# A change to a kernel

A Trainium2 kernel in raw Bass. Each change is traced through the code before it is run; then its result is given, and at the end why.

## The inputs

From the reference program:

~~~python
D_MODEL = 1024
BATCH = 1
SEQ = 1024
DEPTH = 1
ATTN_HEADS = 8
KV_HEADS = 2
HEAD_DIM = 64
ATTN_WIDTH = ATTN_HEADS * HEAD_DIM
KV_WIDTH = KV_HEADS * HEAD_DIM
CONV_CHANNELS = D_MODEL - ATTN_WIDTH
MIX_WIDTH = ATTN_WIDTH + CONV_CHANNELS
IN_WIDTH = ATTN_WIDTH + 2 * KV_WIDTH + 2 * CONV_CHANNELS
CONV_KERNEL = 31
WINDOW = 128
BLOCK = 128
ROPE_THETA = 10000.0
PEER_HEADS = 8
N_KEYS = 128
N_EXPERTS = N_KEYS * N_KEYS
PEER_QDIM = 256
PEER_TOPK = 16
PEER_BLOCK = 128
EPS = 1e-6
NEG = -1e30
kernel_name = "hymba_conformer_swa_peer_block"
_drawn_inputs = setup_inputs
def setup_inputs(seed: int = 0) -> dict:
    key = jax.random.key(seed)
    ks = jax.random.split(key, 20)
    f32 = jnp.float32
    L = DEPTH
    def gain(k, n):
        return (1.0 + 0.02 * jax.random.normal(k, (L, n), f32))
    return {
        "x": jax.random.normal(ks[0], (BATCH, SEQ, D_MODEL), f32),
        "norm_mix_g": gain(ks[1], D_MODEL),
        "w_in": jax.random.normal(ks[2], (L, D_MODEL, IN_WIDTH), f32) * D_MODEL ** -0.5,
        "conv_w": jax.random.normal(ks[3], (L, CONV_KERNEL, CONV_CHANNELS), f32) * CONV_KERNEL ** -0.5,
        "conv_b": 0.02 * jax.random.normal(ks[4], (L, CONV_CHANNELS), f32),
        "conv_ln_g": gain(ks[5], CONV_CHANNELS),
        "conv_ln_b": 0.02 * jax.random.normal(ks[6], (L, CONV_CHANNELS), f32),
        "attn_sinks": 0.5 * jax.random.normal(ks[7], (L, ATTN_HEADS), f32),
        "attn_out_g": gain(ks[8], ATTN_WIDTH),
        "conv_out_g": gain(ks[9], CONV_CHANNELS),
        "w_out": jax.random.normal(ks[10], (L, MIX_WIDTH, D_MODEL), f32) * (0.5 * MIX_WIDTH ** -0.5),
        "norm_ffn_g": gain(ks[11], D_MODEL),
        "peer_w_q": jax.random.normal(ks[12], (L, D_MODEL, PEER_HEADS * PEER_QDIM), f32) * D_MODEL ** -0.5,
        "peer_sub_keys": jax.random.normal(ks[13], (L, PEER_HEADS, 2, N_KEYS, PEER_QDIM // 2), f32) * (PEER_QDIM // 2) ** -0.5,
        "peer_u": jax.random.normal(ks[14], (L, N_EXPERTS, D_MODEL), f32) * D_MODEL ** -0.5,
        "peer_v": jax.random.normal(ks[15], (L, N_EXPERTS, D_MODEL), f32) * 0.5,
        "final_norm_g": (1.0 + 0.02 * jax.random.normal(ks[16], (D_MODEL,), f32)),
    }
def setup_inputs(seed=0):
    import zlib
    import numpy as np
    out = dict(_drawn_inputs(seed))
    spreads = {}
    factors = {'conv_ln_b': 2.792,
     'attn_sinks': 8.0,
     'attn_out_g': 2.986,
     'conv_out_g': 2.864,
     'final_norm_g': 2.86}
    for name, (base, spread) in spreads.items():
        noise = np.random.default_rng([zlib.crc32(name.encode()), seed]).standard_normal(out[name].shape)
        drawn = base * np.exp(spread * noise) if base else spread * noise
        out[name] = __import__('jax').numpy.asarray(drawn.astype(out[name].dtype))
    for name, factor in factors.items():
        out[name] = (out[name] * factor).astype(out[name].dtype)
    return out
~~~

## The kernel

This version passes the check below. Parts that the changes do not touch are left out, as marked.

~~~python
from contextlib import ExitStack
import concourse.bass as bass
from concourse import mybir
P = 128
D = 1024
T = 1024
DK = D // P
NT = T // P
HEADS, KVH, HD = 8, 2, 64
GQ = HEADS // KVH
CONV = 512
CC = CONV // P
TAPS = 31
# ... lines 14 to 17 left out
EPS = 1e-6
NEG = -1e30
LOWEST = -3.0e38
HALF = T // 2
HT = HALF // P
SUB = 32
HOT = 8
# ... lines 25 to 33 left out
PT = HT - 1
HSLOTS = 4
# ... lines 36 to 39 left out
NB = NKEY // 4
WIDTH = 4 * P
# ... lines 42 to 55 left out
VALUE_GROUPS = 28
TICKS = GC + 8
SHARES = (3, 3, 3, 3, 9, 2, 2, 2, 3, 3, 3, 3)
GROUP_SHARES = sum(SHARES)
AHEAD = 6
VS = 7
USLOTS = 3
# ... lines 63 to 76 stand in the diff
G_EPS = CW + CC * TAPS
G_PI = G_EPS + 1
G_END = G_PI + 1
F32 = mybir.dt.float32
F32R = mybir.dt.float32r
U32 = mybir.dt.uint32
# ... lines 83 to 85 left out
AX = mybir.AxisListType
# ... lines 87 to 109 left out
def decoder_block(nc, x, xT, w_in, w_out, w_q, keysT, uT, uX, u_tab, v_tab, ffn_g, consts, params, final_g, out):
    gates = nc.dram_tensor("gates", (NG, P, HALF // SUB, GC, SUB), F32, kind="Internal").ap()
    hidden = nc.dram_tensor("hidden", (PT * P, PITCH), F32, kind="Internal").ap()
# ... lines 113 to 118 left out
    early = ExitStack()
    def sb(name, shape, dt=F32, where=ctx):
        return where.enter_context(nc.sbuf_tensor(name, shape, dt))
    def at(offset, name, shape, dt=F32):
        with ExitStack() as there:
            if offset:
                there.enter_context(nc.sbuf_tensor(f"below_{name}", [P, offset // 4], F32))
            return there.enter_context(nc.sbuf_tensor(name, shape, dt))
    def sem(name):
        return ctx.enter_context(nc.semaphore(name))
    with ctx:
        con = sb("con", [P, C_COS])
        par = sb("par", [P, G_END])
        small = sb("small", [P, 64])
        iota2 = sb("iota2", [P, NKEY, 2], BF16)
        acc = sb("acc", [P, NT, D], where=early)
        ident = con[:, C_ID:C_ID + P]
        ones = con[:, C_ONE:C_ONE + P]
        iota = con[:, C_IOTA:C_IOTA + P]
        hnT = sb("hnT", [P, DK, T], where=early)
        rope = sb("rope", [P, 2, T], where=early)
        wide = sb("wide", [P, DK, T], where=early)
        wbuf = sb("wbuf", [P, 4, DK, P], where=early)
        ubuf = sb("ubuf", [P, CC, T + TAPS - 1], where=early)
        tmp = sb("tmp", [P, 2, T], where=early)
        tmp2 = sb("tmp2", [P, T], where=early)
        rb = sb("rb", [P, T], where=early)
# ... lines 146 to 152 stand in the diff
        early.close()
        o_all = acc[:, HT:NT, :].rearrange("p n (e d) -> p (n e) d", e=2)
        HN, MID = 32768, 65536
        wql = at(MID, "wql", [P, 2, DK, P], F32R)
        keys = at(MID + 8192, "keys", [P, HP, NKEY])
        qc = at(MID + 16384, "qc", [P, 2, T])
# ... lines 159 to 161 left out
        xh = [at(MID + 40960, "xh0", [P, DK, HALF], F32R), at(MID + 90592, "xh1", [P, DK, HALF], F32R)]
        xl = [at(MID + 57344, "xl0", [P, DK, HALF], F32R), at(MID + 106976, "xl1", [P, DK, HALF], F32R)]
# ... lines 164 to 208 left out
        ps = ctx.enter_context(nc.psum_tensor("ps", [P, 8, 512], F32))
        def candidate_sums(i):
            st = s16[:, i, :, :].rearrange("p (h s) k -> p h s k", s=2)
            return [(cand[:, :, a0 * TOPK:a0 * TOPK + na * nb].rearrange("p h (a b) -> p h a b", a=na),
                     st[:, :, 0, a0:a0 + na].unsqueeze(3).to_broadcast([P, PH, na, nb]),
                     st[:, :, 1, 0:nb].unsqueeze(2).to_broadcast([P, PH, na, nb]))
# ... lines 215 to 217 left out
        def bank2(b):
            return ps[:, b:b + 2, :].rearrange("p b n -> p (b n)")
        consts_in, rope_in, params_in = sem("consts_in"), sem("rope_in"), sem("params_in")
        xT_in = [sem(f"xT_in{k}") for k in range(DK)]
        x_in = [sem("x_in0"), sem("x_in1")]
        w_in_slot = [sem(f"w_in_slot{k}") for k in range(4)]
        wq_in_slot = [sem(f"wq_in_slot{k}") for k in range(2)]
# ... lines 225 to 234 stand in the diff
        ao_root, ao_rec, ao_scaled, ao_t, ao_mixed, at_ready, at_added = sems(
            "ao_root ao_rec ao_scaled ao_t ao_mixed at_ready at_added")
        wo_ready, h_ready, h_root, h_rec, h_scaled, h_t, hnT_ready = sems(
            "wo_ready h_ready h_root h_rec h_scaled h_t hnT_ready")
        q_ready, q_copied, ks_ready, ks_free, wqh_ready, wql_ready = sems("q_ready q_copied ks_ready ks_free wqh_ready wql_ready")
        xraw_in = [sem(f"xraw_in{r}") for r in range(QB)]
        hx_ready, lx_ready, x_used, h1_ready, h1_free = sems("hx_ready lx_ready x_used h1_ready h1_free")
        hst_out = [sem(f"hst_out{n}") for n in range(HSLOTS)]
        best_ready, exp_ready, sel_ready, selT_ps, selT_ready = sems("best_ready exp_ready sel_ready selT_ps selT_ready")
        ids_ready = sem("ids_ready")
        el_in = [sem(f"el_in{k}") for k in range(VALUES_IN)]
        xt_in, xt_ready, dot_read, dot_done, hlast_out = sems("xt_in xt_ready dot_read dot_done hlast_out")
        u_got = [sem(f"u_got{k}") for k in range(US)]
        act_ready, wA_ready = sems("act_ready wA_ready")
        x_out, x_back = sems("x_out x_back")
        rows_out, rows_in = sem("rows_out"), [sem("rows_in0"), sem("rows_in1")]
        v_got = [sem(f"v_got{k}") for k in range(VS)]
        cb_done, a_done = sems("cb_done a_done")
        hot_eq, hot_plain, hot_scaled, gp_ready, gp_free = sems("hot_eq hot_plain hot_scaled gp_ready gp_free")
        gates_out = [sem("gates_out0"), sem("gates_out1")]
        xh_ready, xl_ready = sem("xh_ready"), sem("xl_ready")
        u_in = [sem(f"u_in{k}") for k in range(2)]
        v_in = [sem(f"v_in{k}") for k in range(GC)]
        g_in = sem("g_in")
        uh_ready, ul_ready, vh_ready, vl_ready = sems("uh_ready ul_ready vh_ready vl_ready")
        hp_ready, gelu_ready, w_ready, wh_ready, wl_ready = sems("hp_ready gelu_ready w_ready wh_ready wl_ready")
        op_ready, op_free = sems("op_ready op_free")
        f_root, f_ready, fg_in = sems("f_root f_ready fg_in")
        f_out = sem("f_out")
# ... lines 264 to 286 stand in the diff
            def load_wq(m):
                if m >= 2:
                    sp.wait_ge(wql_ready, m - 1)
                sp.dma_start(wqbuf[:, m % 2, :, :], w_q[m]).then_inc(wq_in_slot[m % 2], 16)
            def load_x(Q):
                if Q >= QB:
# ... lines 293 to 299 left out
            def store_hidden(B):
                for n in range(PT):
                    e = B * PT + n
                    sp.wait_ge(h1_free, e + 1)
                    dst = hidden[n * P:(n + 1) * P, B * WIDTH:(B + 1) * WIDTH]
                    if B == NB - 1:
                        sp.dma_start(dst, hlast[:, n, :]).then_inc(hlast_out, 16)
                    else:
                        sp.dma_start(dst, hst[:, e % HSLOTS, :]).then_inc(hst_out[e % HSLOTS], 16)
# ... lines 309 to 318 left out
            sp.dma_start(h_rows[:, :, :], acc[:, :, :]).then_inc(rows_out, 16)
            for Q in range(QB, QB + 3):
                load_x(Q)
            for B in range(NB):
# ... lines 323 to 340 left out
                if B == hot_quarter(HT * BLOCKS - 1) // QB + 1:
                    for b in range(2):
                        sp.wait_ge(gates_out[b], 16 * (HALF // SUB // 2))
# ... lines 344 to 347 left out
            def load_rows(half):
                if half == 0:
                    sp.wait_ge(hlast_out, 16 * PT)
                sp.dma_start(acc[:, half * HT:(half + 1) * HT, :],
                             h_rows[:, half * HT:(half + 1) * HT, :]).then_inc(rows_in[half], 16)
# ... lines 353 to 375 left out
            for n in range(NT):
                sp.wait_ge(f_ready, n + 1)
                sp.dma_start(out[n * P:(n + 1) * P, :], acc[:, n, :]).then_inc(f_out, 16)
            sp.wait_ge(f_out, 16 * NT)
        @block.gpsimd
        def _(pool):
            nc.gpsimd.memset(ubuf[:, :, 0:TAPS - 1], 0.0)
# ... lines 383 to 391 stand in the diff
                                        par[:, B_CONV + c:B_CONV + c + 1], ALU.mult, ALU.add)
                for k in range(1, TAPS):
                    nc.gpsimd.tensor_scalar(tap[:, k % 2, :], ubuf[:, c, k:k + T],
                                            par[:, CW + c * TAPS + k:CW + c * TAPS + k + 1], 0.0, ALU.mult, ALU.add)
                    pool.drain()
                    nc.gpsimd.tensor_tensor(y, y, tap[:, k % 2, :], ALU.add)
                pool.drain()
                pool.sem_inc(conv_pool, 1)
            for m in range(HP):
                pool.wait_ge(wqh_ready, m + 1)
                nc.gpsimd.tensor_tensor(wql[:, m % 2, :, :], wqbuf[:, m % 2, :, :], wqh[:, m % 2, :, :].bitcast(F32),
                                        ALU.subtract).then_inc(wql_ready, 1)
            def scale_hot(n):
# ... lines 405 to 408 left out
                nc.gpsimd.tensor_tensor(hot[:, b % ROWS, 1, :, :].rearrange("p (c e) k -> p c e k", e=2),
                                        marks[:, b % RAW, 1, :, :, :].rearrange("p c k e -> p c e k"),
                                        gate.unsqueeze(3).to_broadcast([P, HOT // 2, 2, NKEY]),
                                        ALU.mult).then_inc(hot_scaled, 1)
            def gather_value(q):
# ... lines 414 to 421 left out
                nc.gpsimd.indirect_dma_start(
                    out=hsel[:, n, k:k + 1], out_offset=None, in_=hidden_items,
                    in_offset=bass.IndirectOffsetOnAxis(ap=idsE[:, n, k:k + 1], axis=0)).then_inc(el_in[c % VALUES_IN], 16)
            def gather_dot(k):
# ... lines 426 to 432 left out
                nc.gpsimd.indirect_dma_start(
                    out=uring[k % US][:, :], out_offset=None, in_=u_rows,
                    in_offset=bass.IndirectOffsetOnAxis(ap=idsA[:, 0, k:k + 1], axis=0)).then_inc(u_got[k % US], 16)
            def gather_row(q):
# ... lines 437 to 443 left out
                nc.gpsimd.indirect_dma_start(
                    out=vring[q % VS][:, :], out_offset=None, in_=v_rows,
                    in_offset=bass.IndirectOffsetOnAxis(ap=idsA[:, n, k:k + 1], axis=0)).then_inc(v_got[q % VS], 16)
            pool.sem_inc(hot_scaled, RAW)
# ... lines 448 to 462 left out
            for step in range(NG * TICKS):
# ... lines 464 to 467 left out
                while rows < rows_end or values < values_end:
                    if rows < rows_end:
                        gather_row(rows)
                        rows += 1
                    if values < values_end:
                        gather_value(values)
# ... lines 474 to 520 stand in the diff
                act.drain()
            for s in range(NS + 1):
                if s < NS:
                    probs(s)
                if s:
                    act.wait_ge(pt_ready, s)
# ... lines 527 to 534 stand in the diff
            out_squares(NT - 1)
            nc.scalar.activation(small[:, 8:16], small[:, 0:8], ACT.Sqrt, bias=par[:, G_EPS:G_PI],
                                 scale=1.0 / 512).then_inc(ao_root, 1)
            def scale_out(n):
                nc.scalar.mul(o_all[:, n, :], o_all[:, n, :], small[:, 16 + n:17 + n]).then_inc(ao_scaled, 1)
            act.wait_ge(ao_rec, 1)
# ... lines 541 to 543 left out
            nc.scalar.mul(rb[:, :], bank2(0), 1.0 / CONV).then_inc(ln_stat, 1)
            for n in range(4, NT):
                scale_out(n)
            def squares(c, k, waits):
# ... lines 548 to 550 left out
                nc.scalar.activation(tmp[:, k % 2, :], hnT[:, 4 + c, :], ACT.Square).then_inc(ln_sq, 1)
            for c in range(CC):
                squares(c, c, c + 1)
            act.wait_ge(ln_used, CC)
            nc.scalar.activation(rb[:, :], bank2(0), ACT.Sqrt, bias=par[:, G_EPS:G_PI], scale=1.0 / CONV).then_inc(ln_stat, 1)
            for c in range(CC):
                act.wait_ge(ln_y, CC + c + 1)
# ... lines 558 to 560 left out
                if CC + c >= 2:
                    act.wait_ge(ln_used, CC + c - 1)
                nc.scalar.activation(tmp[:, c % 2, :], y, ACT.Square).then_inc(ln_sq, 1)
            act.wait_ge(ln_used, 2 * CC)
            nc.scalar.activation(rb[:, :], bank2(0), ACT.Sqrt, bias=par[:, G_EPS:G_PI], scale=1.0 / CONV).then_inc(ln_stat, 1)
            def root(n):
# ... lines 567 to 569 left out
                nc.scalar.activation(small[:, 32 + n:33 + n], small[:, 24 + n:25 + n], ACT.Sqrt,
                                     bias=par[:, G_EPS:G_PI], scale=1.0 / D).then_inc(h_root, 1)
# ... lines 572 to 617 left out
            def evict(B, n):
# ... lines 619 to 622 left out
                dst = hlast[:, n, :] if B == NB - 1 else hst[:, e % HSLOTS, :]
# ... lines 624 to 632 left out
            def gather(n):
# ... lines 634 to 637 left out
                for e in range(HQ):
                    t0 = b * HOT % SUB + e * 4
# ... lines 640 to 698 left out
            def group(g, first=False, last=False):
                for c in range(GC):
# ... lines 701 to 708 left out
                    nc.scalar.copy(vh[:, c, :], v_raw[:, c % VR, :]).then_inc(vh_ready, 1)
# ... lines 710 to 712 left out
                    nc.scalar.activation(hg[:, c % 2, :], ps[:, c % 2, :], ACT.Gelu).then_inc(gelu_ready, 1)
                    act.wait_ge(w_ready, n + 1)
                    nc.scalar.copy(wh[:, c, :], hg[:, c % 2, :]).then_inc(wh_ready, 1)
# ... lines 716 to 721 left out
            def final_root(n0, n1):
                nc.scalar.activation(small[:, 8 + n0:8 + n1], small[:, n0:n1], ACT.Sqrt, bias=par[:, G_EPS:G_PI],
                                     scale=1.0 / D).then_inc(f_root, 1)
# ... lines 725 to 730 left out
            for n in range(HT):
                final_squares(n)
            final_root(0, HT)
            for t in range(HT):
                act.wait_ge(op_free, (NG - 1) * 8 + HT + t + 1)
                final_squares(HT + t)
# ... lines 737 to 784 stand in the diff
                mask = con[:, C_MASK0:C_MASK0 + 2 * P] if n == 0 else con[:, C_MASK:C_MASK + 2 * P]
                sink = par[:, SINK + g * GQ:SINK + (g + 1) * GQ]
                dve.wait_ge(sc_ready, s + 1)
# ... lines 788 to 808 stand in the diff
                    o_all[:, n, g * 256:(g + 1) * 256].rearrange("p (j d) -> p j d", j=GQ),
                    ps[:, out_bank(s), 0:256].rearrange("p (j d) -> p j d", j=GQ),
                    att[:, b, 5, :].unsqueeze(2).to_broadcast([P, GQ, HD]), ALU.mult).then_inc(o_done, 1)
            for s in range(NS + 2):
                if s < NS:
# ... lines 814 to 827 stand in the diff
                    hnT[:, 0:4, n * P:(n + 1) * P], ps[:, 2 + n % 2, :].rearrange("p (m t) -> p m t", m=4),
                    par[:, G_ATT:G_ATT + 4].unsqueeze(2).to_broadcast([P, 4, P]), ALU.mult).then_inc(ao_mixed, 1)
            def add_attention(n):
                dve.wait_ge(x_in[n // HT], 16)
                dve.wait_ge(at_ready, n + 1)
                nc.vector.tensor_tensor(acc[:, n, :], acc[:, n, :], bank2(4 + 2 * (n % 2)), ALU.add).then_inc(at_added, 1)
            dve.wait_ge(ao_root, 1)
            nc.vector.reciprocal(small[:, 16:24], small[:, 8:16]).then_inc(ao_rec, 1)
            dve.wait_ge(ln_stat, 1)
            for c in range(CC):
                y = hnT[:, 4 + c, :]
                nc.vector.tensor_tensor(y, y, rb[:, :], ALU.subtract).then_inc(ln_y, 1)
# ... lines 840 to 844 left out
            for c in range(CC):
                y = hnT[:, 4 + c, :]
                nc.vector.tensor_tensor(y, y, rb[:, :], ALU.mult).then_inc(ln_y, 1)
# ... lines 848 to 852 left out
            for c in range(CC):
                y = hnT[:, 4 + c, :]
                nc.vector.scalar_tensor_tensor(out=y, in0=y, scalar=par[:, G_CONV + c:G_CONV + c + 1], in1=rb[:, :],
                                               op0=ALU.mult, op1=ALU.mult).then_inc(ln_y, 1)
            for n in range(3, NT):
                add_attention(n)
            def normed(n):
                dve.wait_ge(h_t, n + 1)
                nc.vector.tensor_tensor(
                    hnT[:, :, n * P:(n + 1) * P], bank2(4 + 2 * (n % 2)).rearrange("p (m t) -> p m t", m=DK),
                    par[:, G_FFN:G_FFN + DK].unsqueeze(2).to_broadcast([P, DK, P]), ALU.mult).then_inc(hnT_ready, 1)
            def low_x(half, k):
                dve.wait_ge(xh_ready, half * DK + k + 1)
# ... lines 866 to 1052 left out
            def dot(k):
                dve.wait_ge(u_got[k % US], 16 * (k // US + 1))
                row = uring[k % US][:, :]
                nc.vector.scalar_tensor_tensor(out=row, in0=row, scalar=1.0, in1=bank2(6), op0=ALU.mult, op1=ALU.mult,
                                               accum_out=hsel[:, 0, k:k + 1]).then_inc(dot_read, 1)
# ... lines 1058 to 1083 left out
            def group(g, last=False):
# ... lines 1085 to 1087 left out
                for c in range(GC):
# ... lines 1089 to 1092 left out
                    nc.vector.tensor_tensor(vl[:, c, :], v_raw[:, c % VR, :], vh[:, c, :].bitcast(F32),
                                            ALU.subtract).then_inc(vl_ready, 1)
# ... lines 1095 to 1097 left out
                    nc.vector.tensor_tensor(hg[:, c % 2, :].rearrange("p (s t) -> p s t", t=SUB),
                                            hg[:, c % 2, :].rearrange("p (s t) -> p s t", t=SUB),
                                            gt[:, :, c, :], ALU.mult).then_inc(w_ready, 1)
                    rows(c)
                    dve.wait_ge(wh_ready, m + 1)
                    nc.vector.tensor_tensor(wl[:, c, :], hg[:, c % 2, :], wh[:, c, :].bitcast(F32),
                                            ALU.subtract).then_inc(wl_ready, 1)
                for k in range(8):
# ... lines 1106 to 1109 left out
                    dst = acc[:, HT + k % HT, (k // HT) * 512:(k // HT + 1) * 512]
                    nc.vector.tensor_tensor(dst, dst, ps[:, 2 + k % 4, :], ALU.add).then_inc(op_free, 1)
# ... lines 1112 to 1114 left out
            def final_tiles(n0, n1, roots):
                dve.wait_ge(f_root, roots)
                nc.vector.reciprocal(small[:, 16 + n0:16 + n1], small[:, 8 + n0:8 + n1])
                dve.drain()
                for n in range(n0, n1):
                    nc.vector.scalar_tensor_tensor(out=acc[:, n, :], in0=acc[:, n, :], scalar=small[:, 16 + n:17 + n],
                                                   in1=fg[:, :], op0=ALU.mult, op1=ALU.mult).then_inc(f_ready, 1)
# ... lines 1122 to 1124 left out
                final_tiles(n, n + 1, n - HT + 2)
        @block.tensor
        def _(pe):
            mm = nc.tensor.matmul
            pe.wait_ge(consts_in, 16)
            def sum_rows(bank, src, k, n):
# ... lines 1131 to 1187 stand in the diff
                pe.wait_ge(p_ready, s + 1)
                if s:
                    pe.wait_ge(pt_copied, s)
                for j in range(2 * GQ):
                    last = nc.tensor.transpose(ps[:, 4 + j // 4, (j % 4) * P:(j % 4 + 1) * P],
                                               sm[:, s % 3, j // 2, (j % 2) * P:(j % 2 + 1) * P], ident)
                last.then_inc(pt_ready, 1)
# ... lines 1195 to 1234 stand in the diff
            def turn_out(n):
                pe.wait_ge(ao_scaled, n + 1)
                if n >= 2:
                    pe.wait_ge(ao_mixed, n - 1)
                for m in range(4):
                    last = nc.tensor.transpose(ps[:, 2 + n % 2, m * P:(m + 1) * P], o_all[:, n, m * P:(m + 1) * P], ident)
                last.then_inc(ao_t, 1)
            def mix(n, bank, m0, ready):
                for hb in range(2):
                    for m in range(m0, m0 + 4):
                        last = mm(ps[:, bank + hb, :], hnT[:, m, n * P:(n + 1) * P],
                                  wide[:, m, hb * 512:(hb + 1) * 512], start=m == m0, stop=m == m0 + 3)
# ... lines 1247 to 1252 left out
            def sum_squares(r):
                for c in range(CC):
                    pe.wait_ge(ln_sq, r * CC + c + 1)
                    sum_rows(0, tmp[:, c % 2, :], c, CC).then_inc(ln_used, 1)
# ... lines 1257 to 1286 left out
            def key_scores(m):
                for half in range(2):
# ... lines 1289 to 1291 left out
                    for n in range(HT):
                        t0 = half * HALF + n * P
# ... lines 1294 to 1333 left out
            def hidden_quarter(Q):
                B, quarter = divmod(Q, QB)
                pe.wait_ge(lx_ready, Q + 1)
                for n in range(PT):
                    e, t0 = B * PT + n, (n + 1) * P
# ... lines 1339 to 1399 left out
def constants():
# ... lines 1401 to 1405 left out
    half = HD // 2
# ... lines 1407 to 1413 left out
    inv = (10000.0 ** (-np.arange(half) / half)).astype(np.float32)
    ang = np.arange(T, dtype=np.float32)[None, :] * inv[:, None]
    con[:, C_COS:C_COS + T] = np.tile(np.cos(ang.astype(np.float64)), (P // half, 1))
    con[:, C_SIN:C_SIN + T] = np.tile(np.sin(ang.astype(np.float64)), (P // half, 1))
    return con
def kernel(**inputs):
    import numpy as np
    import concourse.bacc as bacc
    from concourse.bass_utils import run_bass_kernel_spmd
    a = {k: np.asarray(inputs[k]) for k in _INS}
    def rows(m):
        return m.reshape(m.shape[0] // P, P, -1).transpose(1, 0, 2)
    def cols(v):
        return v.reshape(-1, P).T
    x = a["x"].reshape(T, D)
# ... lines 1429 to 1435 stand in the diff
    uT = a["peer_u"][0].reshape(NKEY, P, DK, P).transpose(0, 3, 2, 1).reshape(NKEY, P, D)
    uX = a["peer_u"][0].reshape(NB, WIDTH, DK, P).transpose(0, 3, 2, 1)
    u_tab = a["peer_u"][0].reshape(NKEY, P, D)
    v_tab = a["peer_v"][0].reshape(NKEY, P, D)
    conv_w = a["conv_w"][0].T.reshape(CC, P, TAPS).transpose(1, 0, 2).reshape(P, CC * TAPS)
    params = np.concatenate(
        [cols(a["norm_mix_g"][0]), cols(a["norm_ffn_g"][0]), cols(a["attn_out_g"][0]), cols(a["conv_out_g"][0]),
         cols(a["conv_b"][0]), cols(a["conv_ln_g"][0]), cols(a["conv_ln_b"][0]),
         np.tile(a["attn_sinks"][0][None, :], (P, 1)), conv_w, np.full((P, 1), EPS, np.float32),
         PITCH * np.arange(P, dtype=np.float32)[:, None]], axis=1)
    data = {"x": x, "xT": rows(np.ascontiguousarray(x.T)), "w_in": w_blocks, "w_out": rows(a["w_out"][0]), "w_q": w_q,
# ... lines 1447 to 1458 left out
~~~

## The check

Each version is built for the chip and then run in the instruction-level simulator with its race detector on. The run must end, and the outputs must be finite and agree with the reference within bounds. A version can fail by a data race, a semaphore race, a deadlock, NaN or inf, wrong values, a read of memory that it has not written, or a refusal by the build. The simulator fills memory that was never written with NaN and refuses most reads of bytes that still belong to an earlier tile. The race detector takes semaphore waits and drains, with what follows from them, as order. Queue order serves between TensorE's matmuls and transposes, except in the row-tile case below; on another engine it does not order a compute instruction's write after an earlier compute instruction's read, whatever the distance. It also counts as data races, when nothing orders them, two engines on one PSUM bank and 32-partition quadrant, reads included; two matmuls from different row tiles of one tiling mode into one bank and quadrant; and two Pool instructions in which different Q7 cores both read or both write the same 16 partitions, the cores being counted from each operand's start partition. A wait on an engine's compute instruction covers its earlier compute instructions. Most reads of SBUF or PSUM bytes last written under another tensor's name are refused, padding included.

## Change 1, to the kernel above

~~~diff
--- before.py
+++ after.py
@@ -63,14 +63,13 @@
 VR = 2
 PER_GROUP = P // (NG // HT)
 DOT_CHUNKS = P // PER_GROUP
-CH_GATE = (0, 2, 10, 12)
-CH_K, CH_V, CH_Q = 4, 5, 6
+CH_GATE = (0, 2, 7, 5)
+CH_K, CH_Q, CH_V = 4, 9, 13
 NCH = 14
-NCH_ALONE = 12
-LAST_C = CC - 1
-CONV_STEP = 9
-CONV_TAPS = 5
-TAPS_BETWEEN = (12, 8, 4, 4, 2)
+GATE_BLOCKS = (0, 1, 2, 3, 5, 6, 7, 8)
+DVE_CHUNKS = (1, 3, 2)
+def pair_of(blk):
+    return 2 * blk if blk < 3 else 2 * ((blk - 3) % 2)
 C_ID, C_ONE, C_IOTA, C_ROT, C_MASK0, C_MASK, C_COS, C_SIN = 0, 128, 256, 384, 512, 768, 1024, 2048
 C_END = 3072
 G_MIX, G_FFN, G_ATT, G_CONV, B_CONV, LN_G, LN_B, SINK, CW = 0, 8, 16, 20, 24, 28, 32, 36, 44
@@ -146,7 +145,7 @@
         qT = sb("qT", [P, GQ, T], where=early)
         kT = sb("kT", [P, P + T], where=early)
         vv = sb("vv", [P, NT + 1, P], where=early)
-        sm = sb("sm", [P, 3, GQ, 2 * P], where=early)
+        sm = sb("sm", [P, 3, GQ, 2 * P + 4], where=early)
         pT = sb("pT", [P, 2 * GQ, P], where=early)
         att = sb("att", [P, 4, 6, GQ], where=early)
         tap = sb("tap", [P, 2, T], where=early)
@@ -225,10 +224,12 @@
         wout_in, keys_in = sem("wout_in"), sem("keys_in")
         def sems(names):
             return [sem(n) for n in names.split()]
-        pads_ready, sq_ready, sq_used, rms_root, hn_ready = sems("pads_ready sq_ready sq_used rms_root hn_ready")
-        proj_ready = sem("proj_ready")
-        raw_ready, rot_ready, rope_done, v_copied = sems("raw_ready rot_ready rope_done v_copied")
-        gate_out, conv_dve, conv_pool, part_ready, part_out = sems("gate_out conv_dve conv_pool part_ready part_out")
+        pads_ready, xg_ready, sq_upper, rms_root = sems("pads_ready xg_ready sq_upper rms_root")
+        diag_ready, rb_ps, rb_ready = sems("diag_ready rb_ps rb_ready")
+        proj_ready, gate_taken = sems("proj_ready gate_taken")
+        raw_ready, cos_done, rot_ready, rope_done, v_copied = sems("raw_ready cos_done rot_ready rope_done v_copied")
+        gate_out, conv_dve, conv_pool = sems("gate_out conv_dve conv_pool")
+        x_early = sem("x_early")
         ln_sum, ln_stat, ln_y, ln_sq, ln_used = sems("ln_sum ln_stat ln_y ln_sq ln_used")
         sc_ready, sm_ready, sc_free, p_ready, pt_ready, pt_copied, o_ready, o_done = sems(
             "sc_ready sm_ready sc_free p_ready pt_ready pt_copied o_ready o_done")
@@ -264,23 +265,25 @@
         block = ctx.enter_context(nc.Block())
         STEPS = [(n, g) for n in range(NT) for g in range(KVH)]
         NS = len(STEPS)
-        PART_STEPS = 9
         def out_bank(s):
-            return 7 if s >= PART_STEPS and s % 2 else 6
+            return 6 + s % 2
         @block.sync
         def _(sp):
             sp.dma_start(con[:, :], consts[:, 0:C_COS]).then_inc(consts_in, 16)
             sp.dma_start(par[:, :], params).then_inc(params_in, 16)
+            sp.dma_start(wbuf[:, 0, :, :], w_in[0]).then_inc(w_in_slot[0], 16)
             for k in range(DK):
                 sp.dma_start(wide[:, k, :], xT[:, k, :]).then_inc(xT_in[k], 16)
-            for c in range(4):
+            sp.dma_start(wbuf[:, 1, :, :], w_in[1]).then_inc(w_in_slot[1], 16)
+            sp.dma_start(acc[:, 0:HT, :], x[0:HALF, :].rearrange("(n p) d -> p n d", p=P)).then_inc(x_in[0], 16)
+            sp.dma_start(acc[:, HT:NT, :], x[HALF:T, :].rearrange("(n p) d -> p n d", p=P)).then_inc(x_early, 16)
+            for c in range(2, 4):
                 sp.dma_start(wbuf[:, c, :, :], w_in[c]).then_inc(w_in_slot[c], 16)
             sp.dma_start(rope[:, :, :], consts[:, C_COS:C_END].rearrange("p (s t) -> p s t", s=2)).then_inc(rope_in, 16)
             for c in range(4, NCH):
                 sp.wait_ge(proj_ready, c - 3)
                 sp.dma_start(wbuf[:, c % 4, :, :], w_in[c]).then_inc(w_in_slot[c % 4], 16)
-            sp.dma_start(acc[:, 0:HT, :], x[0:HALF, :].rearrange("(n p) d -> p n d", p=P)).then_inc(x_in[0], 16)
-            sp.wait_ge(part_ready, 4)
+            sp.wait_ge(proj_ready, NCH)
             sp.dma_start(wide[:, :, :], w_out).then_inc(wout_in, 16)
             sp.wait_ge(ao_t, NT)
             sp.dma_start(acc[:, HT:NT, :], x[HALF:T, :].rearrange("(n p) d -> p n d", p=P)).then_inc(x_in[1], 16)
@@ -383,9 +386,9 @@
             nc.gpsimd.memset(kT[:, 0:P], 0.0)
             nc.gpsimd.memset(vv[:, 0, :], 0.0).then_inc(pads_ready, 1)
             pool.wait_ge(pads_ready, 1)
-            for c in (0, 2):
+            for c in (0,):
                 u, y = ubuf[:, c, TAPS - 1:], hnT[:, 4 + c, :]
-                pool.wait_ge(gate_out, 2 * c + 2)
+                pool.wait_ge(gate_out, 1)
                 nc.gpsimd.tensor_tensor(u, u, y, ALU.mult)
                 pool.drain()
                 nc.gpsimd.tensor_scalar(y, ubuf[:, c, 0:T], par[:, CW + c * TAPS:CW + c * TAPS + 1],
@@ -474,47 +477,46 @@
                         values += 1
         @block.scalar
         def _(act):
+            act.wait_ge(params_in, 16)
             for k in range(DK):
                 act.wait_ge(xT_in[k], 16)
-                if k >= 2:
-                    act.wait_ge(sq_used, k - 1)
-                nc.scalar.activation(tmp[:, k % 2, :], wide[:, k, :], ACT.Square).then_inc(sq_ready, 1)
-            act.wait_ge(sq_used, DK)
-            act.wait_ge(params_in, 16)
-            nc.scalar.activation(rb[:, :], bank2(0), ACT.Sqrt, bias=par[:, G_EPS:G_PI], scale=1.0 / D).then_inc(rms_root, 1)
+                nc.scalar.mul(wide[:, k, :], wide[:, k, :], par[:, G_MIX + k:G_MIX + k + 1]).then_inc(xg_ready, 1)
+            act.wait_ge(x_in[0], 16)
+            for n in range(HT):
+                nc.scalar.activation(tmp[:, 0, :], acc[:, n, :], ACT.Square, accum_out=small[:, 48 + n:49 + n])
+                act.drain()
+            act.wait_ge(sq_upper, 1)
+            nc.scalar.activation(small[:, 56:64], small[:, 48:56], ACT.Sqrt, bias=par[:, G_EPS:G_PI],
+                                 scale=1.0 / D).then_inc(rms_root, 1)
+            act.wait_ge(rb_ps, 1)
+            nc.scalar.copy(rb[:, :], bank2(6)).then_inc(rb_ready, 1)
             def copy_raw(r, blk):
                 act.wait_ge(proj_ready, blk + 1)
                 if r >= 2:
-                    act.wait_ge(rope_done, r - 1)
-                nc.scalar.copy(tmp[:, r % 2, :], bank2(2 * (blk % 2))).then_inc(raw_ready, 1)
-            def gated(c):
-                act.wait_ge(proj_ready, CH_GATE[c] + 1)
-                nc.scalar.copy(ubuf[:, c, TAPS - 1:], bank2(0)).then_inc(gate_out, 1)
-                act.wait_ge(proj_ready, CH_GATE[c] + 2)
-                nc.scalar.activation(hnT[:, 4 + c, :], bank2(2), ACT.Sigmoid).then_inc(gate_out, 1)
-            gated(0)
-            gated(1)
+                    act.wait_ge(rot_ready, r - 1)
+                nc.scalar.copy(tmp[:, r % 2, :], bank2(pair_of(blk))).then_inc(raw_ready, 1)
+            def gated(c, taken):
+                act.wait_ge(gate_taken, taken)
+                y = hnT[:, 4 + c, :]
+                nc.scalar.activation(y, y, ACT.Sigmoid).then_inc(gate_out, 1)
+            gated(0, 2)
+            gated(1, 4)
             copy_raw(0, CH_K)
-            act.wait_ge(proj_ready, CH_V + 1)
-            nc.scalar.copy(vv[:, 1:NT + 1, :].rearrange("p n d -> p (n d)"), bank2(2 * (CH_V % 2))).then_inc(v_copied, 1)
+            gated(3, 6)
+            gated(2, 8)
             for j in range(GQ):
                 copy_raw(1 + j, CH_Q + j)
-            gated(2)
-            def copy_part(j):
-                act.wait_ge(part_ready, j + 1)
-                t0 = j % 2 * HALF
-                dst = ubuf[:, LAST_C, TAPS - 1 + t0:TAPS - 1 + t0 + HALF] if j < 2 else hnT[:, 4 + LAST_C, t0:t0 + HALF]
-                nc.scalar.copy(dst, ps[:, 7, :]).then_inc(part_out, 1)
-                if j == 3:
-                    act.drain()
-                    y = hnT[:, 4 + LAST_C, :]
-                    nc.scalar.activation(y, y, ACT.Sigmoid).then_inc(gate_out, 2)
+            act.wait_ge(proj_ready, CH_V + 1)
+            for n in range(NT):
+                last = nc.scalar.mul(vv[:, 1 + n, :], ps[:, pair_of(CH_V) + n // 4, (n % 4) * P:(n % 4 + 1) * P],
+                                     small[:, 56 + n:57 + n])
+            last.then_inc(v_copied, 1)
             def probs(s):
                 act.wait_ge(sm_ready, s + 1)
                 for j in range(GQ):
-                    nc.scalar.activation(sm[:, s % 3, j, :], sm[:, s % 3, j, :], ACT.Exp, bias=att[:, s % 4, 1, j:j + 1],
-                                         accum_out=att[:, s % 4, 3, j:j + 1])
-                nc.scalar.activation(att[:, s % 4, 4, :], att[:, s % 4, 2, :], ACT.Exp).then_inc(p_ready, 1)
+                    last = nc.scalar.activation(sm[:, s % 3, j, 0:2 * P + 1], sm[:, s % 3, j, 0:2 * P + 1], ACT.Exp,
+                                                bias=att[:, s % 4, 1, j:j + 1], accum_out=att[:, s % 4, 3, j:j + 1])
+                last.then_inc(p_ready, 1)
             def out_squares(n):
                 act.wait_ge(o_done, 2 * n + 2)
                 nc.scalar.activation(tmp2[:, 0:512], o_all[:, n, :], ACT.Square, accum_out=small[:, n:n + 1])
@@ -527,8 +529,6 @@
                     if s >= 2:
                         act.wait_ge(o_ready, s - 1)
                     nc.scalar.copy(pT[:, :, :].rearrange("p j q -> p (j q)"), bank2(4)).then_inc(pt_copied, 1)
-                if s % 2 == 0 and 2 <= s <= 8:
-                    copy_part(s // 2 - 1)
                 if s % 2 and s >= 5:
                     out_squares((s - 5) // 2)
             out_squares(NT - 2)
@@ -737,48 +737,82 @@
                 final_root(HT + t, HT + t + 1)
         @block.vector
         def _(dve):
+            dve.wait_ge(x_early, 16)
+            for n in range(HT, NT):
+                nc.vector.scalar_tensor_tensor(out=tmp2[:, :], in0=acc[:, n, :], scalar=1.0, in1=acc[:, n, :],
+                                               op0=ALU.mult, op1=ALU.mult, accum_out=small[:, 48 + n:49 + n])
+                dve.drain()
+            dve.sem_inc(sq_upper, 1)
             dve.wait_ge(rms_root, 1)
-            nc.vector.reciprocal(rb[:, :], rb[:, :])
+            nc.vector.reciprocal(small[:, 56:64], small[:, 56:64])
             dve.drain()
-            for k in range(DK):
-                nc.vector.scalar_tensor_tensor(out=wide[:, k, :], in0=wide[:, k, :], scalar=par[:, G_MIX + k:G_MIX + k + 1],
-                                               in1=rb[:, :], op0=ALU.mult, op1=ALU.mult).then_inc(hn_ready, 1)
+            nc.vector.tensor_tensor(tmp[:, 1, :].rearrange("p (n k) -> p n k", n=NT),
+                                    ident.unsqueeze(1).to_broadcast([P, NT, P]),
+                                    small[:, 56:64].unsqueeze(2).to_broadcast([P, NT, P]), ALU.mult).then_inc(diag_ready, 1)
             dve.wait_ge(pads_ready, 1)
+            def scaled_gate(c, half):
+                blk = CH_GATE[c] + half
+                dst = hnT[:, 4 + c, :] if half else ubuf[:, c, TAPS - 1:]
+                dve.wait_ge(proj_ready, blk + 1)
+                nc.vector.tensor_tensor(dst, bank2(pair_of(blk)), rb[:, :], ALU.mult).then_inc(gate_taken, 1)
             def gate_values(c):
                 u = ubuf[:, c, TAPS - 1:]
-                dve.wait_ge(gate_out, 2 * c + 2)
+                dve.wait_ge(gate_out, (0, 1, 3, 2).index(c) + 1)
                 nc.vector.tensor_tensor(u, u, hnT[:, 4 + c, :], ALU.mult)
-            def first_tap(c):
+            def taps(c, k0, k1):
+                for k in range(k0, k1):
+                    w = par[:, CW + c * TAPS + k:CW + c * TAPS + k + 1]
+                    dve.drain()
+                    if k == 0:
+                        nc.vector.tensor_scalar(bank2(6), ubuf[:, c, 0:T], w, par[:, B_CONV + c:B_CONV + c + 1],
+                                                ALU.mult, ALU.add)
+                    elif k < TAPS - 1:
+                        nc.vector.scalar_tensor_tensor(out=bank2(6), in0=ubuf[:, c, k:k + T], scalar=w, in1=bank2(6),
+                                                       op0=ALU.mult, op1=ALU.add)
+                    else:
+                        nc.vector.scalar_tensor_tensor(out=hnT[:, 4 + c, :], in0=ubuf[:, c, k:k + T], scalar=w, in1=bank2(6),
+                                                       op0=ALU.mult, op1=ALU.add).then_inc(conv_dve, 1)
+            def turn_cos(r):
+                dst = kT[:, P:P + T] if r == 0 else qT[:, r - 1, :]
+                blk = CH_Q + r - 1 if r else CH_K
+                dve.wait_ge(raw_ready, r + 1)
+                nc.vector.tensor_tensor(dst, bank2(pair_of(blk)), rope[:, 0, :], ALU.mult).then_inc(cos_done, 1)
+            def turn_sin(r):
+                dst = kT[:, P:P + T] if r == 0 else qT[:, r - 1, :]
+                dve.wait_ge(rot_ready, r + 1)
+                nc.vector.tensor_tensor(bank2(4), bank2(4), rope[:, 1, :], ALU.mult)
                 dve.drain()
-                nc.vector.tensor_scalar(hnT[:, 4 + c, :], ubuf[:, c, 0:T], par[:, CW + c * TAPS:CW + c * TAPS + 1],
-                                        par[:, B_CONV + c:B_CONV + c + 1], ALU.mult, ALU.add)
-            def add_tap(c, k):
-                y = hnT[:, 4 + c, :]
-                dve.drain()
-                nc.vector.scalar_tensor_tensor(out=y, in0=ubuf[:, c, bass.ds(k, T)],
-                                               scalar=par[:, bass.ds(k + CW + c * TAPS, 1)], in1=y,
-                                               op0=ALU.mult, op1=ALU.add)
+                nc.vector.tensor_tensor(dst, dst, bank2(4), ALU.add).then_inc(rope_done, 1)
+            dve.wait_ge(rb_ready, 1)
+            scaled_gate(0, 0)
+            scaled_gate(0, 1)
+            dve.wait_ge(rope_in, 16)
+            for r in range(2):
+                nc.vector.tensor_tensor(rope[:, r, :], rope[:, r, :], rb[:, :], ALU.mult)
+            scaled_gate(1, 0)
+            scaled_gate(1, 1)
             gate_values(1)
-            first_tap(1)
-            def turned(r):
-                dst = kT[:, P:P + T] if r == 0 else qT[:, r - 1, :]
-                dve.wait_ge(raw_ready, r + 1)
-                nc.vector.tensor_tensor(dst, tmp[:, r % 2, :], rope[:, 0, :], ALU.mult)
-                dve.wait_ge(rot_ready, r + 1)
-                nc.vector.tensor_tensor(tmp2[:, :], bank2(4), rope[:, 1, :], ALU.mult)
-                dve.drain()
-                nc.vector.tensor_tensor(dst, dst, tmp2[:, :], ALU.add).then_inc(rope_done, 1)
-            taps = 1
-            for r, count in enumerate(TAPS_BETWEEN):
-                for k in range(taps, taps + count):
-                    add_tap(1, k)
-                taps += count
-                if r == len(TAPS_BETWEEN) - 1:
-                    dve.drain()
-                    dve.sem_inc(conv_dve, 1)
-                if r == 0:
-                    dve.wait_ge(rope_in, 16)
-                turned(r)
+            taps(1, 0, 10)
+            turn_cos(0)
+            taps(1, 10, 20)
+            scaled_gate(3, 0)
+            turn_sin(0)
+            taps(1, 20, TAPS)
+            scaled_gate(3, 1)
+            gate_values(3)
+            taps(3, 0, 6)
+            scaled_gate(2, 0)
+            taps(3, 6, 18)
+            scaled_gate(2, 1)
+            taps(3, 18, TAPS)
+            gate_values(2)
+            taps(2, 0, 1)
+            for j in range(GQ - 1):
+                turn_cos(1 + j)
+                taps(2, 1 + 10 * j, 11 + 10 * j)
+                turn_sin(1 + j)
+            turn_cos(GQ)
+            turn_sin(GQ)
             def soft(s):
                 n, g = STEPS[s]
                 b, m = s % 4, s % 3
@@ -788,21 +822,17 @@
                 if s >= 3:
                     dve.wait_ge(pt_ready, s - 2)
                 nc.vector.scalar_tensor_tensor(
-                    out=sm[:, m, :, :], in0=bank2(2 * (s % 2)).rearrange("p (j k) -> p j k", j=GQ), scalar=float(HD) ** -0.5,
+                    out=sm[:, m, :, 0:2 * P], in0=bank2(2 * (s % 2)).rearrange("p (j k) -> p j k", j=GQ), scalar=float(HD) ** -0.5,
                     in1=mask.unsqueeze(1).to_broadcast([P, GQ, 2 * P]), op0=ALU.mult, op1=ALU.add).then_inc(sc_free, 1)
+                nc.vector.tensor_copy(sm[:, m, :, 2 * P:2 * P + 1], sink.unsqueeze(2))
                 dve.drain()
-                nc.vector.tensor_reduce(att[:, b, 0, :], sm[:, m, :, :], AX.X, ALU.max)
+                nc.vector.tensor_reduce(att[:, b, 0, :], sm[:, m, :, 0:2 * P + 1], AX.X, ALU.max)
                 dve.drain()
-                nc.vector.tensor_tensor(att[:, b, 0, :], att[:, b, 0, :], sink, ALU.max)
-                dve.drain()
-                nc.vector.tensor_scalar(att[:, b, 1, :], att[:, b, 0, :], -1.0, None, ALU.mult)
-                nc.vector.tensor_tensor(att[:, b, 2, :], sink, att[:, b, 0, :], ALU.subtract).then_inc(sm_ready, 1)
+                nc.vector.tensor_scalar(att[:, b, 1, :], att[:, b, 0, :], -1.0, None, ALU.mult).then_inc(sm_ready, 1)
             def weighted(s):
                 n, g = STEPS[s]
                 b = s % 4
                 dve.wait_ge(o_ready, s + 1)
-                nc.vector.tensor_tensor(att[:, b, 3, :], att[:, b, 3, :], att[:, b, 4, :], ALU.add)
-                dve.drain()
                 nc.vector.reciprocal(att[:, b, 5, :], att[:, b, 3, :])
                 dve.drain()
                 nc.vector.tensor_tensor(
@@ -814,14 +844,6 @@
                     soft(s)
                 if s >= 2:
                     weighted(s - 2)
-                if s == CONV_STEP:
-                    gate_values(LAST_C)
-                    first_tap(LAST_C)
-                elif s > CONV_STEP:
-                    for k in range(1 + (s - CONV_STEP - 1) * CONV_TAPS, min(TAPS, 1 + (s - CONV_STEP) * CONV_TAPS)):
-                        add_tap(LAST_C, k)
-            dve.drain()
-            dve.sem_inc(conv_dve, 1)
             def mixed_out(n):
                 dve.wait_ge(ao_t, n + 1)
                 nc.vector.tensor_tensor(
@@ -1131,57 +1153,68 @@
                 for hb in range(2):
                     last = mm(ps[:, bank + hb, :], ones, src[:, hb * 512:(hb + 1) * 512], start=k == 0, stop=k == n - 1)
                 return last
-            for k in range(DK):
-                pe.wait_ge(sq_ready, k + 1)
-                sum_rows(0, tmp[:, k % 2, :], k, DK).then_inc(sq_used, 1)
             def rotate(r):
                 pe.wait_ge(raw_ready, r + 1)
                 if r:
                     pe.wait_ge(rope_done, r)
+                else:
+                    pe.wait_ge(gate_taken, 3)
                 for hb in range(2):
                     last = mm(ps[:, 4 + hb, :], con[:, C_ROT:C_ROT + P], tmp[:, r % 2, hb * 512:(hb + 1) * 512],
                               start=True, stop=True)
                 last.then_inc(rot_ready, 1)
-            pe.wait_ge(rms_root, 1)
-            for blk in range(NCH_ALONE):
+            def taken(blk):
+                if blk in GATE_BLOCKS:
+                    pe.wait_ge(gate_taken, GATE_BLOCKS.index(blk) + 1)
+                elif blk == CH_K:
+                    pe.wait_ge(raw_ready, 1)
+                    pe.wait_ge(cos_done, 1)
+                else:
+                    pe.wait_ge(raw_ready, blk - CH_Q + 2)
+                    pe.wait_ge(cos_done, blk - CH_Q + 2)
+            for blk in range(NCH):
                 pe.wait_ge(w_in_slot[blk % 4], 16 * (blk // 4 + 1))
-                back = blk - 2
-                if 0 <= back < CH_K:
-                    pe.wait_ge(gate_out, back + 1)
-                elif back == CH_K:
-                    pe.wait_ge(raw_ready, 1)
-                elif back == CH_V:
-                    pe.wait_ge(v_copied, 1)
-                elif back >= CH_Q:
-                    pe.wait_ge(raw_ready, back - CH_Q + 2)
-                w = wbuf[:, blk % 4, :, :]
+                if blk == 2:
+                    pe.wait_ge(diag_ready, 1)
+                    for n in range(NT):
+                        last = mm(ps[:, 6 + n // 4, (n % 4) * P:(n % 4 + 1) * P], ones, tmp[:, 1, n * P:(n + 1) * P],
+                                  start=True, stop=True)
+                    last.then_inc(rb_ps, 1)
+                if blk in (3, 4):
+                    taken(blk - 3)
+                elif blk >= 5:
+                    taken(blk - 2)
+                w, bank = wbuf[:, blk % 4, :, :], pair_of(blk)
                 if blk == CH_V:
                     for n in range(NT):
                         for k in range(DK):
-                            last = mm(ps[:, 2 + n // 4, (n % 4) * P:(n % 4 + 1) * P], wide[:, k, n * P:(n + 1) * P],
+                            last = mm(ps[:, bank + n // 4, (n % 4) * P:(n % 4 + 1) * P], wide[:, k, n * P:(n + 1) * P],
                                       w[:, k, :], start=k == 0, stop=k == DK - 1)
+                        if n == 3:
+                            rotate(GQ)
                 else:
                     for k in range(DK):
                         if blk == 0:
-                            pe.wait_ge(hn_ready, k + 1)
+                            pe.wait_ge(xg_ready, k + 1)
                         for hb in range(2):
-                            last = mm(ps[:, 2 * (blk % 2) + hb, :], w[:, k, :], wide[:, k, hb * 512:(hb + 1) * 512],
+                            last = mm(ps[:, bank + hb, :], w[:, k, :], wide[:, k, hb * 512:(hb + 1) * 512],
                                       start=k == 0, stop=k == DK - 1)
                 last.then_inc(proj_ready, 1)
-                if blk == CH_V:
+                if blk == CH_K + 1:
                     rotate(0)
-                if CH_Q < blk <= CH_Q + GQ:
+                if CH_Q < blk < CH_V:
                     rotate(blk - CH_Q)
             def scores(s):
                 n, g = STEPS[s]
                 if s >= 2:
                     pe.wait_ge(sc_free, s - 1)
+                elif s == 0:
+                    pe.wait_ge(v_copied, 1)
                 for j in range(GQ):
                     last = mm(ps[:, 2 * (s % 2) + j // 2, (j % 2) * 256:(j % 2 + 1) * 256],
                               qT[g * HD:(g + 1) * HD, j, n * P:(n + 1) * P], kT[g * HD:(g + 1) * HD, n * P:n * P + 2 * P],
                               start=True, stop=True)
                 last.then_inc(sc_ready, 1)
-            pe.wait_ge(gate_out, 6)
             pe.wait_ge(rope_done, 1 + GQ)
             pe.wait_ge(pads_ready, 1)
             def turn_probs(s):
@@ -1195,40 +1228,24 @@
             def weigh(s):
                 n, g = STEPS[s]
                 pe.wait_ge(pt_copied, s + 1)
-                if s == PART_STEPS:
-                    pe.wait_ge(part_out, 4)
-                elif s > PART_STEPS:
+                if s == 0:
+                    pe.wait_ge(conv_dve, len(DVE_CHUNKS))
+                elif s >= 2:
                     pe.wait_ge(o_done, s - 1)
-                elif s:
-                    pe.wait_ge(o_done, s)
                 for j in range(GQ):
                     for kb in range(2):
                         last = mm(ps[:, out_bank(s), j * HD:(j + 1) * HD], pT[:, 2 * j + kb, :],
                                   vv[:, n + kb, g * HD:(g + 1) * HD], start=kb == 0, stop=kb == 1)
                 last.then_inc(o_ready, 1)
-            def project_part(j, part):
-                blk = NCH_ALONE + j // 2
-                if part == 0:
-                    pe.wait_ge(w_in_slot[blk % 4], 16 * (blk // 4 + 1))
-                    if j:
-                        pe.wait_ge(part_out, j)
-                for k in range(part * DK // 2, (part + 1) * DK // 2):
-                    last = mm(ps[:, 7, :], wbuf[:, blk % 4, k, :], wide[:, k, j % 2 * HALF:(j % 2 + 1) * HALF],
-                              start=k == 0, stop=k == DK - 1)
-                if part:
-                    last.then_inc(part_ready, 1)
             scores(0)
             scores(1)
             for s in range(NS):
                 turn_probs(s)
                 if s + 2 < NS:
                     scores(s + 2)
-                if s < 8:
-                    project_part(s // 2, s % 2)
                 weigh(s)
             pe.wait_ge(sc_free, NS)
-            pe.wait_ge(conv_dve, CC - 2)
-            pe.wait_ge(conv_pool, 2)
+            pe.wait_ge(conv_pool, 1)
             for c in range(CC):
                 last = sum_rows(0, hnT[:, 4 + c, :], c, CC)
             last.then_inc(ln_sum, 1)
@@ -1429,7 +1446,7 @@
     w_in = a["w_in"][0]
     q_cols = np.arange(HEADS * HD).reshape(KVH, GQ, HD).transpose(1, 0, 2).reshape(GQ, P)
     gated = [np.arange(g + c * P, g + (c + 1) * P) for c in range(CC) for g in (768, 1280)]
-    blocks = gated[0:4] + [np.arange(512, 640), np.arange(640, 768), *q_cols] + gated[4:]
+    blocks = gated[0:4] + [np.arange(512, 640)] + gated[6:8] + gated[4:6] + [*q_cols, np.arange(640, 768)]
     w_blocks = np.stack([rows(w_in[:, b]) for b in blocks])
     w_q = np.stack([rows(b) for b in np.split(a["peer_w_q"][0], HP, axis=1)])
     keysT = a["peer_sub_keys"][0].reshape(HP, NKEY, P).transpose(2, 0, 1)
~~~

### Trace

1. Hunks in order.
   - Constants: block order becomes `CH_GATE = (0, 2, 7, 5)`, K at 4, Q at 9..12, V at 13. `pair_of` gives the bank pairs.
   - `sm`: rows grow from 256 to 260 columns.
   - Semaphores: `xg_ready`, `sq_upper`, `diag_ready`, `rb_ps`, `rb_ready`, `gate_taken`, `cos_done`, `x_early` come in. The `sq_*`, `hn_ready` and `part_*` ones go.
   - Sync: x is loaded early into both halves of `acc`, and `wide` is reused after `proj_ready` reaches 14.
   - Pool: only conv chunk 0 remains.
   - Scalar: gains go into `wide`, squares are taken per token, `rb` is copied from banks 6-7, sigmoid is in place, V is scaled by `small[:, 56+n]`.
   - Vector: upper squares, reciprocal, diagonal into `tmp[:, 1]`, scaled gates, taps in `bank2(6)`, rope split in two, sink as column 256.
   - Tensor: new block loop, new `taken`, and `weigh` waits.
   - Host: `blocks` is reordered.

2. Space. Bytes per partition: con 4096, par 680, small 256, iota2 512, acc 32768, hnT 32768, rope 8192, wide 32768, wbuf 16384, ubuf 16864, tmp 8192, tmp2 4096, rb 4096, qT 16384, kT 4608, vv 4608, sm 3*4*260*4 = 12480, pT 4096, att 384, tap 8192. The sum is 212424. The Trainium skill's page on SBUF leaves about 208 KiB, which is 212992. It fits with about 400 bytes to spare, and rounding `par` up to a 32-byte multiple adds 24.

3. Block order against the host. Blocks 0..3 are chunks 0 and 1, 4 is K, `gated[6:8]` puts chunk 3 at 5 and 6, `gated[4:6]` puts chunk 2 at 7 and 8, then Q at 9..12 and V at 13. `CH_GATE[2] = 7` and `CH_GATE[3] = 5` agree.

4. PSUM pairs in the block loop. `pair_of` gives 0, 2, 4 for blocks 0..2, then 0, 2 alternating from block 3.
   - Block 3 reuses pair 0 after `gate_taken` 1; block 4 reuses pair 2 after 2.
   - Block 5 calls `taken(3)`, which is `gate_taken` 4. Block 6 calls `taken(4)`, both `raw_ready` 1 and `cos_done` 1.
   - Block 11 calls `taken(9)`: raw 2 and cos 2. Block 13 calls `taken(11)`: raw 4 and cos 4.
   - The Vector order (0,0), (0,1), (1,0), (1,1), (3,0), (3,1), (2,0), (2,1) is the order of `GATE_BLOCKS`.
   - `rotate(0)` overwrites banks 4-5, where block 2 lived, after `gate_taken` 3.
   Scalar and Vector both read a Q pair, but `turn_cos` waits `raw_ready`, set by the Scalar copy itself. No bank is shared unordered.

5. Can the loop deadlock? `rotate(0)` runs after block 5 and needs `raw_ready` 1, from block 4. `scaled_gate(3, 0)` needs block 5, then `turn_sin(0)` needs `rotate(0)`; neither needs block 7. `rotate(1)` after block 10 needs `rope_done` 1, already given. In block 13, `rotate(4)` needs `raw_ready` 5, from block 12 and `rot_ready` 3, and `rope_done` 4 from `turn_sin(3)`, which needs `rotate(3)` after block 12. Every producer precedes its waiter.

6. New first reads on Vector. The opening squares read `acc` after `x_early`; `small[:, 52:56]` is followed by a drain and `sq_upper`. The reciprocal follows `rms_root`. Next comes:
   `ident.unsqueeze(1).to_broadcast([P, NT, P])`
   with `ident = con[:, C_ID:C_ID + P]`. Who orders this read after the load of `con`? The writer is `sp.dma_start(con[:, :], consts[:, 0:C_COS]).then_inc(consts_in, 16)`.

7. Follow the waits backwards. Vector's waits before this instruction are `x_early` and `rms_root` alone; the printed block begins with them. `rms_root` comes from Scalar, whose waits to that point are `params_in`, `xT_in[k]`, `x_in[0]` and `sq_upper`, with that block's opening also printed in full. `sq_upper` leads back to `x_early`. The Sync queue has no wait before these loads. `pe.wait_ge(consts_in, 16)` is on TensorE, and nothing from TensorE reaches Vector before the diagonal: `rb_ready`, which leads back to TensorE, is waited on only afterwards. `xg_ready` runs from Scalar to TensorE, the wrong direction.

8. Does `params_in` or `x_early`, issued later on the same Sync queue, stand in for `consts_in`? The Trainium skill's page on DMA says that completion is not FIFO per issuing engine, that nothing orders DMAs across the 16 engines, and that the ordering available is the DMA's own completion semaphore. A later load's semaphore at 16 therefore does not order the load of `con`. In time the constants probably land long before, so the values would be right; the order is nevertheless missing. In the version before, Vector's printed early work did not read `con`; its first `con` use was the mask after `sc_ready`, which comes from TensorE after `consts_in`. The diagonal moves the first `con` read ahead of any such chain.

9. Taps in `bank2(6)`. Banks 6-7 hold the broadcast until Scalar's copy to `rb`; Vector waits `rb_ready` first. Each tap is preceded by a drain, so the in-place accumulation and the next chunk's tap 0 are ordered. Chunk 2 covers 0, 1..10, 11..20, 21..30. Three `conv_dve` increments meet `len(DVE_CHUNKS)` in `weigh(0)` before attention output takes bank 6, and bank 7 follows on TensorE. Each tap after tap 0 has one PSUM input and one SBUF tensor, which the engine allows.

10. Gates and rope. `gate_values(3)` waits `gate_out` 3, reached only after `gate_taken` 6, so it also follows Vector's own writes of `u`. `rope` is multiplied by `rb` in place, and drains inside `taps(1, 0, 10)` precede `turn_cos(0)`. Scaling after rotation is valid because the factor is per token column. `tmp[:, 1]` is overwritten by `copy_raw(1, 9)` after Scalar has passed `rb_ps`.

11. Attention. `soft` writes columns 0..255 and the sink column, drains, and reduces over 257; the Exp sums 257 columns into `att[.., 3]`, so the denominator includes the sink. Reuse of `sm` slot s % 3 is held by `pt_ready` s - 2. `scores(0)` waits `v_copied` for banks 0-1, and `rope_done` 5 covers banks 2-3 and 4-5. `wide` is replaced after `proj_ready` 14, with all projections done.

12. Weighing. Numerics, banks, counts and space close. One access stays open: the Vector read of `ident` for the diagonal against the DMA into `con`, with neither `consts_in` nor anything following from it in Vector's past. It is missing on every schedule and is met before any projection is consumed. The remaining doubt is whether the detector counts queue-mates among DMAs as ordered. The forecast is a data race on `con`.

Verdict before the run: it fails with a data race (chance of passing: 22 in 100).

### Result

The version passed the check. It also gave the right result on a Trainium2 chip.

## Why change 1 passed

A near version failed with a data race:

~~~text
PsumBankConflict: PSUM bank conflict (core 0): DVE READ(ps) and the earlier Activation READ(ps) both use PSUM bank 2, partitions 0-31, and nothing orders them: the earlier instruction is Activation instruction #17 and engine DVE is only synchronized with Activation instructions through #16.
Prior Instruction I-5901 : ACT TensorCopy wait:S[proj_ready]>=5 out=[dt.float32@tmp_set:[[2048, 128], [1, 1024]]] in=[dt.float32@ps_set+1024:[[4096, 128], [1, 1024]]]  update:S[raw_ready]++1
[cut]
~~~

From that version to this one:

~~~diff
--- before.py
+++ after.py
@@ -776,5 +776,5 @@
                 dst = kT[:, P:P + T] if r == 0 else qT[:, r - 1, :]
                 blk = CH_Q + r - 1 if r else CH_K
-                dve.wait_ge(proj_ready, blk + 1)
+                dve.wait_ge(raw_ready, r + 1)
                 nc.vector.tensor_tensor(dst, bank2(pair_of(blk)), rope[:, 0, :], ALU.mult).then_inc(cos_done, 1)
             def turn_sin(r):
~~~

The riskiest place is a projection pair that two engines read. Scalar's `copy_raw` copies `bank2(pair_of(blk))` to `tmp`, and Vector's `turn_cos` multiplies the same pair by the cosine. The skill page on PSUM says that ScalarE and VectorE reads of one bank and quadrant collide on the chip, reads included.

The line that keeps them apart is `dve.wait_ge(raw_ready, r + 1)`, since the copy itself increments `raw_ready`. The near version had `dve.wait_ge(proj_ready, blk + 1)` there. That only proves TensorE finished, and it releases Vector and Scalar together. Its message shows this: the Scalar instruction has `proj_ready>=5` and updates `raw_ready`, so it is `copy_raw(0, CH_K)`. Block 4 gives `pair_of(4) = 2`, the bank named. Vector was synchronized through Scalar instruction #16, and the copy is #17.

Overwriting is held too: `taken` waits for both `raw_ready` and `cos_done`.

The `ident` read is likely ordered through `x_early`. `con` and that half of `acc` are both 128-partition loads on the Sync queue, so by the DMA page each uses all 16 engines. Its increments are strongly ordered writes that land after earlier writes of the same engine. How the checker models this is not shown.

The trace in hindsight. Step 8 went wrong. It took "completion is not FIFO per issuing engine" as covering every pair of loads, and concluded that `x_early` cannot stand in for `consts_in`. The page's example is a later load on one engine after an earlier one on 16. The same passage says that each engine's increment lands only after every earlier write from that engine. Counting engines for `con[:, :]`, `par[:, :]` and `acc[:, HT:NT, :]` gives 128 partitions and 16 engines each, all issued by `sp` with `con` first. A full 16 on `x_early`, or on `params_in` through `rms_root`, therefore likely covers `con` as well.

Step 12 then called the order missing "on every schedule" and forecast a data race on `con`, although it also doubted how the detector treats loads on one queue. The right result on the chip alone does not prove this order.

Step 4 had quoted the deciding order correctly: `turn_cos` waits `raw_ready`, set by the Scalar copy. The space sum of step 2 recounts to 212424, with about 400 bytes left.

To carry over. Where a change lets a second engine read a PSUM pair, check that its wait is on the first reader and not only on the TensorE producer. Before calling a missing DMA wait a race, compare the engine counts of the earlier load and of a later awaited load on the same queue.
